# A change to a kernel

A Trainium2 kernel in Tile. Each change is traced through the code before it is run; then its result is given, and at the end why.

## The inputs

From the reference program:

~~~python
D_MODEL = 1024
BATCH = 1
SEQ = 1024
DEPTH = 1
W_SSM = 256
W_RWKV = 256
W_CONV = 256
W_FFT = 256
D_MIX = W_SSM + W_RWKV + W_CONV + W_FFT
D_IN_PROJ = W_SSM + 3 * W_RWKV + 3 * W_CONV + W_FFT
SSM_CH = 16
SSM_GROUPS = W_SSM // SSM_CH
SSM_STATE = 64
DT_MIN = 1e-3
DT_MAX = 1e-1
RWKV_HEAD = 64
RWKV_HEADS = W_RWKV // RWKV_HEAD
DECAY_LORA = 64
AAA_LORA = 64
GATE_LORA = 160
RWKV_DECAY_SCALE = math.exp(-0.5)
RWKV_GN_EPS = 64e-5
CONV_WIDTH = 3
FFT_GROUPS = 4
FFT_CH = W_FFT // FFT_GROUPS
D_FF = int(math.ceil(8 * D_MODEL / 3 / 256)) * 256
DEEPNORM_ALPHA = (2 * DEPTH) ** 0.25
DEEPNORM_BETA = (8 * DEPTH) ** -0.25
LN_EPS = 1e-5
kernel_name = 'hybrid_parallel_head_encoder'
_first_inputs = setup_inputs
_narrow_inputs = setup_inputs
~~~

The reference program's inputs, by name, type and shape:

~~~text
x: float32 [1, 1024, 1024]
ln0_g: float32 [1024]
ln0_b: float32 [1024]
w_in: float32 [1, 1024, 2048]
s5_lambda_re: float32 [1, 2, 16, 64]
s5_lambda_im: float32 [1, 2, 16, 64]
s5_log_dt: float32 [1, 2, 16]
s5_b_re: float32 [1, 16, 64, 16]
s5_b_im: float32 [1, 16, 64, 16]
s5_c_re: float32 [1, 2, 16, 16, 64]
s5_c_im: float32 [1, 2, 16, 16, 64]
s5_d: float32 [1, 16, 16]
s5_glu_w: float32 [1, 256, 256]
s5_glu_b: float32 [1, 256]
rwkv_mu_rkv: float32 [1, 2, 768]
rwkv_mu_w: float32 [1, 2, 1024]
rwkv_mu_a: float32 [1, 2, 1024]
rwkv_mu_g: float32 [1, 1024]
rwkv_w0: float32 [1, 2, 256]
rwkv_w1: float32 [1, 2, 1024, 64]
rwkv_w2: float32 [1, 2, 64, 256]
rwkv_a0: float32 [1, 2, 256]
rwkv_a1: float32 [1, 2, 1024, 64]
rwkv_a2: float32 [1, 2, 64, 256]
rwkv_g1: float32 [1, 1024, 160]
rwkv_g2: float32 [1, 160, 256]
rwkv_k_k: float32 [1, 256]
rwkv_k_a: float32 [1, 256]
rwkv_r_k: float32 [1, 4, 64]
rwkv_gn_g: float32 [1, 256]
rwkv_gn_b: float32 [1, 256]
conv_w: float32 [1, 3, 256]
w_out: float32 [1, 1024, 1024]
ln1_g: float32 [1, 1024]
ln1_b: float32 [1, 1024]
ffn_w1: float32 [1, 1024, 2816]
ffn_w3: float32 [1, 1024, 2816]
ffn_w2: float32 [1, 2816, 1024]
ln2_g: float32 [1, 1024]
ln2_b: float32 [1, 1024]
~~~

## The kernel

This version passes the check below. Parts that the changes do not touch are left out, as marked.

~~~python
import math
from contextlib import ExitStack
import numpy as np
import concourse.bacc as bacc
import concourse.bass as bass
import concourse.tile as tile
from concourse import mybir
from concourse.bass_utils import run_bass_kernel_spmd
from concourse.masks import make_identity
F32 = mybir.dt.float32
R = mybir.dt.float32r
I32 = mybir.dt.int32
AF = mybir.ActivationFunctionType
ALU = mybir.AluOpType
PSUM = bass.MemoryType.PSUM
DRAM = bass.MemoryType.DRAM
S = 1024
D = 1024
FF = 2816
NT = S // 128
NK = D // 128
NF = FF // 128
ALPHA = 2 ** 0.25
LN_EPS = 1e-5
GN_EPS = 64e-5
DECAY = math.exp(-0.5)
VEC = {}
# ... lines 28 to 32 left out
):
    VEC[_name] = (_n, _cols)
    _n += _cols
NVEC = _n
def pack(inp):
    f = lambda a: np.ascontiguousarray(np.asarray(a, np.float32))
    a = {k: np.asarray(v) for k, v in inp.items()}
    col = lambda v: v.reshape(-1, 128).T
    s5 = lambda v: v[0].transpose(0, 2, 1).reshape(128, 16)
    vec = np.concatenate([
        col(a["ln0_g"]), col(a["ln0_b"]), col(a["rwkv_mu_rkv"][0]), col(a["rwkv_w0"][0]),
        col(a["rwkv_a0"][0]), col(a["rwkv_k_k"][0]), col(a["rwkv_k_a"][0]), col(a["rwkv_r_k"][0]),
        col(a["rwkv_gn_g"][0]), col(a["rwkv_gn_b"][0]), col(a["conv_w"][0]), col(a["s5_glu_b"][0]),
        col(a["rwkv_mu_w"][0]), col(a["rwkv_mu_a"][0]), col(a["rwkv_mu_g"][0]),
        s5(a["s5_lambda_re"]), s5(a["s5_lambda_im"]), np.repeat(a["s5_log_dt"][0], 64, axis=0),
    ], axis=1)
    rows = np.stack([a["ln0_g"], a["ln0_b"], a["ln1_g"][0], a["ln1_b"][0], a["ln2_g"][0], a["ln2_b"][0]])
    w_in = a["w_in"][0].reshape(8, 128, 16, 128).transpose(2, 1, 0, 3).reshape(16, 128, 1024)
    lora = np.concatenate([a["rwkv_w1"][0][0], a["rwkv_a1"][0][0], a["rwkv_w1"][0][1], a["rwkv_a1"][0][1],
                           a["rwkv_g1"][0]], axis=1)
    lora = lora.reshape(8, 128, 416).transpose(1, 0, 2)
    z = np.zeros((64, 256), np.float32)
    la2 = np.stack([np.block([[a["rwkv_w2"][0][d], z], [z, a["rwkv_a2"][0][d]]]) for d in range(2)])
    g2 = np.concatenate([a["rwkv_g2"][0], np.zeros((96, 256), np.float32)]).reshape(2, 128, 256)
    bt = lambda v: np.concatenate([v[0].transpose(1, 0, 2).reshape(64, 256)] * 2)
    ct = lambda v: v[0].transpose(0, 3, 1, 2).reshape(128, 256)
    s5m = np.concatenate([bt(a["s5_b_re"]), bt(a["s5_b_im"]), ct(a["s5_c_re"]), ct(a["s5_c_im"])], axis=1)
    ff = lambda w: w[0].reshape(8, 128, NF, 128).transpose(2, 1, 0, 3).reshape(NF, 128, 1024)
    s = np.arange(512)
    ang = 2 * np.pi * ((s[:, None] * s[None, :]) % 1024) / 1024
    seq = np.stack([np.cos(ang), np.sin(ang)]) / 256.0
    seq = seq.reshape(2, 4, 128, 512)
    c = np.arange(64)
    ca = 2 * np.pi * ((c[:, None] * c[None, :]) % 64) / 64
    chan = np.stack([np.kron(np.eye(2), np.cos(ca)), np.kron(np.eye(2), np.sin(ca))])
    alt = np.where(np.arange(512) % 2 == 0, 1.0, -1.0) / 256.0
    lo = np.tril(np.ones((64, 64)))
    st = np.tril(np.ones((64, 64)), -1)
    masks = np.zeros((128, 4 * 64 + 2 * 1024 + 128))
    for d, (m_in, m_st) in enumerate(((lo, st), (lo.T, st.T))):
        masks[:, d * 64:d * 64 + 64] = np.tile(m_st.T, (2, 1))
        masks[:, 128 + d * 64:128 + d * 64 + 64] = np.tile(m_in.T, (2, 1))
    t = np.arange(1024)
    masks[:, 256:1280] = (t % 64 != 0)[None, :]
    masks[:, 1280:2304] = (t % 64 != 63)[None, :]
    masks[:, 2304:2432] = np.kron(np.eye(2), np.ones((64, 64)))
    return {
        "x": f(a["x"][0]), "vec": f(vec), "rows": f(rows), "w_in": f(w_in), "lora": f(lora),
        "la2": f(la2), "g2": f(g2), "s5m": f(s5m), "s5d": f(a["s5_d"][0].T), "glu": f(a["s5_glu_w"][0]),
        "w_out": f(a["w_out"][0].reshape(8, 128, 1024)), "w1": f(ff(a["ffn_w1"])), "w3": f(ff(a["ffn_w3"])),
        "w2": f(a["ffn_w2"][0].reshape(NF, 128, 1024)),
        "seq": f(seq), "chan": f(chan), "alt": f(np.stack([alt, alt])), "masks": f(masks),
    }
def run(g):
    for _ in g:
        pass
def weave(*parts):
    live = [[start, i, g] for i, (g, start) in enumerate(parts)]
    while live:
        w = min(live)
        try:
            w[0] += next(w[2])
        except StopIteration:
            live.remove(w)
class Trunk:
    def __init__(self, nc, tc, A, dbg=None):
        self.nc, self.tc, self.A, self.dbg = nc, tc, A, dbg
        self.uid = 0
        self.parts = ("s5", "fft", "conv", "rwkv", "out")
    def dump(self, name, ap):
        if self.dbg is not None:
            self.dbg(self.nc, name, ap)
    def name(self, s):
        self.uid += 1
        return f"{s}_{self.uid}"
    def v(self, name, i=0):
        return self.vec[:, VEC[name][0] + i:VEC[name][0] + i + 1]
    def mm3(self, out, whi, wlo, xhi, xlo, start, stop):
        mm = self.nc.tensor.matmul
        mm(out, whi, xhi, start=start, stop=False)
        mm(out, whi, xlo, start=False, stop=False)
        mm(out, wlo, xhi, start=False, stop=stop)
    def row_stats(self, pool, xt, n, eps, keep=None):
        nc = self.nc
        nch = (n + 511) // 512
        st = pool.tile([128, nch, 6], F32, tag="bnst", name=self.name("bnst"), bufs=2)
        for i in range(nch):
            nc.vector.bn_stats(out=st[:, i, :], in_=xt[:, i * 512:min(n, (i + 1) * 512)])
        mv = pool.tile([128, 2], F32, tag="bnmv", name=self.name("bnmv"), bufs=2)
        nc.vector.bn_aggr(out=mv, in_=st)
        r = pool.tile([128, 4], F32, tag="bnr", name=self.name("bnr"), bufs=2)
        if keep is not None:
            nc.vector.tensor_copy(out=keep[:, 0:1], in_=mv[:, 0:1])
            mean, rstd = keep[:, 0:1], keep[:, 1:2]
        else:
            mean, rstd = mv[:, 0:1], r[:, 0:1]
        ts = nc.vector.tensor_scalar
        nc.scalar.activation(out=r[:, 1:2], in_=mv[:, 1:2], func=AF.Sqrt, bias=self.eps[:, 1:2])
        nc.vector.reciprocal(out=r[:, 2:3], in_=r[:, 1:2])
        ts(out=r[:, 1:2], in0=mv[:, 1:2], scalar1=eps, scalar2=r[:, 2:3], op0=ALU.add, op1=ALU.mult)
        ts(out=r[:, 1:2], in0=r[:, 1:2], scalar1=r[:, 2:3], scalar2=-0.5, op0=ALU.mult, op1=ALU.mult)
        ts(out=rstd, in0=r[:, 1:2], scalar1=1.5, scalar2=r[:, 2:3], op0=ALU.add, op1=ALU.mult)
        return mean, rstd
    def rsqrt(self, out, v, t0, t1, eps):
        nc = self.nc
        nc.vector.tensor_scalar_add(t0, v, eps)
        nc.scalar.activation(out=t1, in_=t0, func=AF.Sqrt)
        nc.vector.reciprocal(out=out, in_=t1)
        nc.vector.tensor_tensor(out=t1, in0=out, in1=out, op=ALU.mult)
        nc.vector.tensor_tensor(out=t1, in0=t1, in1=t0, op=ALU.mult)
        nc.vector.tensor_scalar(out=t1, in0=t1, scalar1=-0.5, scalar2=1.5, op0=ALU.mult, op1=ALU.add)
        nc.vector.tensor_tensor(out=out, in0=out, in1=t1, op=ALU.mult)
    def t(self, tag, shape, name, dt=F32):
        return self.m.tile(shape, dt, tag=tag, name=self.name(name), bufs=2 if tag in ("WH", "WL") else 1)
    def ps(self, tag, shape, name):
        n = {"pj": 3, "fs": 2, "q": 3}[tag]
        return self.pp.tile(shape, F32, tag=tag, name=self.name(name), bufs=n)
    def build(self):
        tc = self.tc
        with tc.tile_pool(name="const", bufs=1) as cp, tc.tile_pool(name="dram", bufs=1, space=DRAM) as dp, \
                tc.tile_pool(name="hT", bufs=1, side="right") as hp:
            self.dp, self.cp, self.hp = dp, cp, hp
            self.consts(cp)
            self.hhi = hp.tile([128, NT, NK, 128], R, tag="HA", name="hhi")
            self.hlo = hp.tile([128, NT, NK, 128], R, tag="HB", name="hlo")
            with tc.tile_pool(name="m", bufs=1) as m, tc.tile_pool(name="mp", bufs=1, space=PSUM) as pp:
                self.m, self.pp = m, pp
                with ExitStack() as pools:
                    self.done = set()
                    def project():
                        for part in (self.fourier, self.s5_project, self.lora_project, self.rkv_project, self.conv):
                            yield from part()
                            self.done.add(part.__name__)
                    def mix():
                        with tc.tile_pool(name="s5s", bufs=1) as xp:
                            yield from self.s5(xp)
                        self.late = pools.enter_context(tc.tile_pool(name="late", bufs=1))
                        yield from self.until("rkv_project")
                        yield from self.rwkv_first()
                    self.start()
                    with ExitStack() as after:
                        for ins in self.norm_end:
                            after.enter_context(tc.issue_after(ins.ins))
                        weave((project(), 0), (mix(), 0))
                    self.rwkv()
                    self.raws = ["WR", "T7"]
                    self.out_proj()
                    self.ffn()
    def until(self, part):
        while part not in self.done:
            yield 1
    def consts(self, cp):
        nc, A = self.nc, self.A
        self.vec = cp.tile([128, NVEC], F32, name="vec")
        nc.scalar.dma_start(out=self.vec, in_=A["vec"])
        self.ident = cp.tile([128, 128], F32, name="ident")
        make_identity(nc, self.ident)
        self.ones = cp.tile([128, 128], F32, name="ones64")
        nc.scalar.dma_start(out=self.ones, in_=A["masks"][:, 2304:2432])
        self.mk = cp.tile([128, 256], F32, name="rkmask")
        nc.scalar.dma_start(out=self.mk, in_=A["masks"][:, 0:256])
        self.chan = cp.tile([128, 2, 128], F32, name="chan")
        nc.scalar.dma_start(out=self.chan, in_=A["chan"].rearrange("a p n -> p a n"))
        self.eps = cp.tile([128, 2], F32, name="eps")
        nc.vector.memset(self.eps[:, 0:1], 1e-12)
        nc.vector.memset(self.eps[:, 1:2], LN_EPS)
        self.st0 = cp.tile([128, NT, 2], F32, name="st0")
        self.omu = cp.tile([128, 12], F32, name="omu")
        o, n = VEC["mu_rkv"]
        nc.vector.tensor_scalar(out=self.omu, in0=self.vec[:, o:o + n], scalar1=-1.0, scalar2=1.0,
                                op0=ALU.mult, op1=ALU.add)
        self.hb0 = cp.tile([128, 8], F32, name="hb0")
        o = VEC["w0"][0]
        nc.vector.tensor_scalar_mul(self.hb0, self.vec[:, o:o + 8], 0.5)
        self.d_y = self.dp.tile([8, 128, S], F32, name="d_y")
        self.d_t = self.dp.tile([128, S], F32, name="d_t")
        self.d_u = self.dp.tile([2, 128, 8, 128], F32, name="d_u")
        self.d_g = self.dp.tile([2, 128, S], F32, name="d_g")
        self.d_b = self.dp.tile([2, 2, 128, S], F32, name="d_b")
        self.d_r = self.dp.tile([2, 128, 16, 64], F32, name="d_r")
        self.d_p = self.dp.tile([2, 2, 128, 16, 2, 64], F32, name="d_p")
    def norm0(self):
        nc, A = self.nc, self.A
        sp = self.m
        for t in range(NT):
            xt = self.t(f"P{t}" if t < 6 else f"T{t - 1}", [128, D], "xt")
            nc.sync.dma_start(out=xt, in_=A["x"][t * 128:(t + 1) * 128, :])
            mean, rstd = self.row_stats(sp, xt, D, LN_EPS, self.st0[:, t])
            xn = xt
            last = [nc.vector.tensor_scalar(out=xn, in0=xt, scalar1=mean, scalar2=rstd,
                                            op0=ALU.subtract, op1=ALU.mult)]
            hf = self.t(f"C{1 + t % 2}", [128, 8, 128], "hf")
            for q in range(2):
                ps = self.ps("pj", [128, 4, 128], "n0ps")
                for k in range(4):
                    nc.tensor.transpose(ps[:, k, :], xn[:, (4 * q + k) * 128:(4 * q + k + 1) * 128], self.ident)
                for k in range(4):
                    kt = 4 * q + k
                    af = nc.scalar.activation(out=hf[:, kt, :], in_=ps[:, k, :], func=AF.Identity,
                                              scale=self.v("ln0_g", kt), bias=self.v("ln0_b", kt))
            (nc.scalar.copy if t in (2, 5) else nc.vector.tensor_copy)(out=self.hhi[:, t], in_=hf)
            pl = nc.gpsimd.tensor_tensor(out=self.hlo[:, t], in0=hf, in1=self.hhi[:, t].bitcast(F32), op=ALU.subtract)
            self.norm_end = [last[0], af, pl]
            yield 4.5
    def start(self):
        norm = self.norm0()
        self.fz = [self.t(tag, [128, S], "fz") for tag in ("LA1", "T7")]
        z = [self.block(self.load(14 + b), lambda n, ps, b=b: self.nc.scalar.copy(
            out=self.fz[b][:, n * 512:(n + 1) * 512], in_=ps)) for b in range(2)]
        for i in range(4):
            next(norm)
        for b in range(2):
            next(z[b])
            next(norm)
            next(norm)
        run(norm)
        run(z[0])
        run(z[1])
    def s5_project(self):
        for b in range(2):
            uu = self.t("P4", [128, 8, 128], "s5uu")
            yield from self.block(self.load(b), lambda k, ps: self.nc.scalar.copy(
                out=uu[:, :, k * 64:(k + 1) * 64].rearrange("p j c -> p c j"),
                in_=ps.rearrange("p (c j) -> p c j", j=8)))
            self.nc.sync.dma_start(out=self.d_u[b], in_=uu)
    def split(self, raw):
        nc = self.nc
        hi = self.m.tile([128, NK, 128], R, tag="WH", name=self.name("wh"), bufs=2)
        lo = self.m.tile([128, NK, 128], R, tag="WL", name=self.name("wl"), bufs=2)
        nc.scalar.copy(out=hi, in_=raw)
        nc.gpsimd.tensor_tensor(out=lo, in0=raw, in1=hi.bitcast(F32), op=ALU.subtract)
        return hi, lo
    def load(self, cb):
        raw = self.t("WR", [128, NK, 128], "wraw")
        self.nc.sync.dma_start(out=raw, in_=self.A["w_in"][cb])
        return self.split(raw)
    def block(self, w, evac):
        hi, lo = w() if callable(w) else w
        for n in range(2):
            ps = self.ps("pj", [128, 512], "proj")
            r = slice(4 * n, 4 * n + 4)
            for k in range(NK):
                self.mm3(ps, hi[:, k, :], lo[:, k, :], self.hhi[:, r, k, :], self.hlo[:, r, k, :],
                         k == 0, k == NK - 1)
            evac(n, ps)
            yield 5.2
    def conv(self):
        nc = self.nc
        sl = lambda n: slice(n * 512, (n + 1) * 512)
        for b in range(2):
            cg = self.t("C1", [128, S], "cg")
            yield from self.block(self.load(10 + b), lambda n, ps: nc.scalar.copy(out=cg[:, sl(n)], in_=ps))
            z = self.t("C2", [128, S + 2], "cz")
            nc.gpsimd.memset(z[:, 0:1], 0.0)
            nc.gpsimd.memset(z[:, S + 1:S + 2], 0.0)
            yield from self.block(self.load(12 + b), lambda n, ps: nc.vector.tensor_tensor(
                out=z[:, 1 + n * 512:1 + (n + 1) * 512], in0=ps, in1=cg[:, sl(n)], op=ALU.mult))
            nc.scalar.mul(out=cg, in_=z[:, 1:S + 1], mul=self.v("conv_w", 2 + b))
            nc.vector.scalar_tensor_tensor(out=cg, in0=z[:, 0:S], scalar=self.v("conv_w", b), in1=cg,
# ... lines 292 to 294 left out
            yield from self.block(self.load(8 + b), lambda n, ps: nc.vector.tensor_tensor(
                out=cg[:, sl(n)], in0=ps, in1=cg[:, sl(n)], op=ALU.mult))
            nc.sync.dma_start(out=self.d_y[4 + b], in_=cg)
            self.dump(f"yc{b}", cg)
    def fourier(self):
# ... lines 300 to 305 left out
        for b in range(2):
# ... lines 307 to 312 left out
            e = self.m.tile([128, 6], F32, tag="fe", name=self.name("fe"))
# ... lines 314 to 322 left out
            yield 4
            pe = self.ps("fs", [128, 512], "fpe")
            nc.tensor.matmul(pe[:, 0:2], self.chan[:, 0], e[:, 0:2], start=True, stop=True)
            nc.vector.tensor_copy(out=ed, in_=pe[:, 0:2])
            zs = self.t("T6", [128, 2, 4, 128], "fzs")
            for i, src in enumerate((zp, zm)):
                pz = self.ps("fs", [128, 4, 128], "fpz")
                for j in range(4):
                    nc.tensor.matmul(pz[:, j, :], src[:, j * 128:(j + 1) * 128], self.chan[:, i], start=True, stop=True)
                nc.scalar.copy(out=zs[:, i], in_=pz)
            yield 5
            pa = self.ps("fs", [128, 512], "fpa")
            for j in range(4):
                nc.tensor.matmul(pa, zs[:, 0, j, :], tab(0, j), start=j == 0, stop=j == 3)
            nc.vector.scalar_tensor_tensor(out=a, in0=alt, scalar=ed[:, 0:1], in1=pa, op0=ALU.mult, op1=ALU.add)
            pb = self.ps("fs", [128, 512], "fpb")
            for j in range(4):
                nc.tensor.matmul(pb, zs[:, 1, j, :], tab(1, j), start=j == 0, stop=j == 3)
# ... lines 341 to 360 left out
    def exp(self, pool, out, x, n):
        nc = self.nc
        k = pool.tile([128, n], F32, tag="xk", name=self.name("xk"))
        r = pool.tile([128, n], F32, tag="xr", name=self.name("xr"))
        p = pool.tile([128, n], F32, tag="xp", name=self.name("xp"))
        ki = pool.tile([128, n], I32, tag="xi", name=self.name("xi"))
# ... lines 367 to 379 left out
    def s5(self, xp):
        yield from self.s5_small(xp)
        for b in range(2):
            yield from self.s5_tables(xp, b)
            yield from self.s5_run(xp, b)
        yield from self.s5_glu()
    def s5_small(self, xp):
        nc, A = self.nc, self.A
        G = 16
        ve, ga = nc.vector, nc.gpsimd
        vv = lambda n: self.vec[:, VEC[n][0]:VEC[n][0] + 16]
        small = lambda nm: xp.tile([128, G], F32, name="s5" + nm)
# ... lines 392 to 404 left out
        ve.tensor_scalar(out=t1, in0=t1, scalar1=-0.5, scalar2=math.pi / 2, op0=ALU.mult, op1=ALU.add)
        nc.scalar.activation(out=sn, in_=z, func=AF.Sin, scale=0.5)
        nc.scalar.activation(out=cs, in_=t1, func=AF.Sin)
        ve.tensor_tensor(out=ui, in0=sn, in1=cs, op=ALU.mult)
        ve.tensor_scalar_mul(ui, ui, 2.0)
        ve.tensor_tensor(out=ur, in0=sn, in1=sn, op=ALU.mult)
        ve.tensor_scalar(out=ur, in0=ur, scalar1=-2.0, scalar2=1.0, op0=ALU.mult, op1=ALU.add)
        pr = xp.tile([128, G, 9], F32, name="s5pr")
        pi = xp.tile([128, G, 9], F32, name="s5pi")
        w0 = xp.tile([128, G, 4], F32, name="s5w0")
        w1 = xp.tile([128, G, 4], F32, name="s5w1")
# ... lines 416 to 457 left out
        bb, cc, bq = ([x2[:, o + 512 * i + 256 * j:o + 512 * i + 256 * j + 256].rearrange("p (g h) -> p g h", g=G)
                       for j in range(2)] for i in range(3))
        self.bb, self.cc, self.bq = bb, cc, bq
# ... lines 461 to 467 left out
        qi = self.qi = [xp.tile([128, G, 8], F32, name=f"s5qin{i}") for i in range(2)]
        qo = self.qo = [xp.tile([128, G, 9], F32, name=f"s5qout{i}") for i in range(2)]
# ... lines 470 to 475 left out
        self.nq = xp.tile([128, G, 9], F32, name="s5nq")
        ga.tensor_scalar_mul(self.nq, qo[1], -1.0)
        dd = xp.tile([16, G], F32, name="s5dd")
        nc.scalar.dma_start(out=dd, in_=A["s5d"])
        self.dg = xp.tile([16, G, 16], F32, name="s5dg")
        ga.tensor_tensor(out=self.dg, in0=dd.unsqueeze(2).to_broadcast([16, G, 16]),
                         in1=self.ident[0:16, 0:16].unsqueeze(1).to_broadcast([16, G, 16]), op=ALU.mult)
    def s5_tables(self, xp, b):
        nc = self.nc
        G = 8
# ... lines 486 to 550 left out
    def s5_run(self, xp, b):
        nc = self.nc
        G = 8
        n = G * 128
        run = self.t("X1", [128, 4 * n], "s5run")
# ... lines 556 to 625 left out
    def gelu(self, t, out, x):
        nc = self.nc
        c = math.sqrt(2 / math.pi)
        nc.scalar.activation(out=t, in_=x, func=AF.Square)
        nc.vector.tensor_scalar(out=t, in0=t, scalar1=0.044715 * c, scalar2=c, op0=ALU.mult, op1=ALU.add)
        nc.vector.tensor_tensor(out=t, in0=x, in1=t, op=ALU.mult)
        nc.scalar.activation(out=t, in_=t, func=AF.Tanh)
        nc.vector.tensor_scalar(out=t, in0=t, scalar1=0.5, scalar2=0.5, op0=ALU.mult, op1=ALU.add)
        v = lambda a: a.rearrange("p g (i h) -> p g i h", i=8)
        nc.vector.tensor_tensor(out=out, in0=v(x), in1=v(t), op=ALU.mult)
    def s5_glu(self):
# ... lines 637 to 640 left out
        for b in range(2):
            for n in range(2):
# ... lines 643 to 646 left out
                sg = tmp[:, 512 + 512 * n:1024 + 512 * n]
                nc.scalar.activation(out=sg, in_=ps, func=AF.Sigmoid, bias=self.v("glu_b", b))
                nc.vector.tensor_tensor(out=sg, in0=sg, in1=self.yt[b][:, n * 512:(n + 1) * 512], op=ALU.mult)
                nc.sync.dma_start(out=self.d_y[b, :, n * 512:(n + 1) * 512], in_=sg)
                self.dump(f"ya{b}{n}", sg)
                yield 2
    def rkv_project(self):
        nc = self.nc
        self.p3 = []
        for i in range(6):
            t = self.t(f"P{i}", [128, S + 2], "p3")
            nc.gpsimd.memset(t[:, 0:1], 0.0)
            nc.gpsimd.memset(t[:, S + 1:S + 2], 0.0)
            yield from self.block(self.load(2 + i), lambda n, ps: nc.scalar.copy(
                out=t[:, 1 + n * 512:1 + (n + 1) * 512], in_=ps))
            self.p3.append(t)
    def lora_project(self):
        nc, A = self.nc, self.A
        self.la = []
        sl = lambda n: slice(n * 512, (n + 1) * 512)
        sl1 = lambda n: slice(1 + n * 512, 1 + (n + 1) * 512)
        def weights(c0, n, mus):
            raw = self.t("P3", [128, NK, 128], "lraw")
            nc.sync.dma_start(out=raw[:, :, :n], in_=A["lora"][:, :, c0:c0 + n])
            mw = self.t("P2", [128, NK, 128], "lmw")
            step = n // len(mus)
            for k in range(NK):
                for i, (mu, o) in enumerate(mus):
                    nc.vector.tensor_scalar_mul(mw[:, k, i * step:(i + 1) * step],
                                                raw[:, k, i * step:(i + 1) * step], self.v(mu, o + k))
            return raw, mw
        def padded(tag):
            t = self.t(tag, [128, S + 2], "lb")
            nc.gpsimd.memset(t[:, 0:1], 0.0)
            nc.gpsimd.memset(t[:, S + 1:S + 2], 0.0)
            return t
        for d in range(2):
# ... lines 684 to 688 left out
            yield from self.block(self.split(raw), lambda n, ps: nc.vector.tensor_tensor(
                out=la[:, sl(n)], in0=ps, in1=lb[:, 2 * d + n * 512:2 * d + (n + 1) * 512], op=ALU.add))
            nc.scalar.activation(out=la[0:64], in_=la[0:64], func=AF.Tanh)
            self.la.append(la)
        raw, mw = weights(256, 128, (("mu_g", 0),))
# ... lines 694 to 697 left out
        nc.gpsimd.tensor_tensor(out=raw, in0=raw, in1=mw, op=ALU.subtract)
        yield from self.block(self.split(raw), lambda n, ps: nc.vector.scalar_tensor_tensor(
            out=ga[:, sl(n)], in0=gb[:, sl(n)], scalar=0.5, in1=ps, op0=ALU.mult, op1=ALU.add))
        nc.scalar.activation(out=ga, in_=ga, func=AF.Sigmoid)
        raw, mw = weights(384, 32, (("mu_g", 0),))
        nc.gpsimd.memset(raw[:, :, 64:128], 0.0)
        nc.gpsimd.tensor_tensor(out=raw[:, :, 0:32], in0=raw[:, :, 0:32], in1=mw[:, :, 0:32], op=ALU.subtract)
        nc.gpsimd.tensor_copy(out=raw[:, :, 32:64], in_=mw[:, :, 0:32])
        lb = padded("P0")
        def evac(n, ps):
            nc.scalar.copy(out=lb[0:32, sl1(n)], in_=ps[32:64])
            nc.scalar.copy(out=gc[0:32, sl(n)], in_=ps[0:32])
        yield from self.block(self.split(raw), evac)
        nc.vector.tensor_tensor(out=gb[0:32], in0=lb[0:32, 0:S], in1=lb[0:32, 2:S + 2], op=ALU.add)
        nc.vector.scalar_tensor_tensor(out=gb[0:32], in0=gb[0:32], scalar=0.5, in1=gc[0:32],
                                       op0=ALU.mult, op1=ALU.add)
        nc.gpsimd.memset(gc, 0.0)
        nc.scalar.activation(out=gc[0:32], in_=gb[0:32], func=AF.Sigmoid)
        g2 = self.t("P3", [128, 2, 256], "g2")
        nc.sync.dma_start(out=g2, in_=A["g2"].rearrange("k p n -> p k n"))
        for b in range(2):
            gate = self.t(f"P{2 * b}", [128, S], "gate")
            for n in range(2):
                ps = self.ps("fs", [128, 512], "gps")
                nc.tensor.matmul(ps, g2[:, 0, b * 128:(b + 1) * 128], ga[:, sl(n)], start=True, stop=False)
                nc.tensor.matmul(ps, g2[:, 1, b * 128:(b + 1) * 128], gc[:, sl(n)], start=False, stop=True)
                nc.scalar.copy(out=gate[:, sl(n)], in_=ps)
                yield 2
            nc.sync.dma_start(out=self.d_g[b], in_=gate)
    def rwkv_first(self):
        nc, A = self.nc, self.A
        self.la2 = self.late.tile([128, 2, 512], F32, tag="MW", name="la2")
        nc.sync.dma_start(out=self.la2, in_=A["la2"].rearrange("d p n -> p d n"))
        self.rr, self.av, self.bk, self.dt, self.ak = ([None] * 2 for _ in range(5))
        rav = self.t("X1", [128, 2, 16, 3, 64], "rav")
        self.rr[0], self.av[0] = rav[:, :, :, 0, :], rav[:, :, :, 1:3, :]
        self.bk[0] = self.t("X2", [128, 2, 16, 2, 64], "bk")
        for d in range(2):
            yield from self.rk_prep(d)
        self.dt[0] = self.t("TT", [128, 16, 2, 128], "dt")
        yield from self.rk_inverse(0, self.t("T7", [128, 1024], "abd"), self.t("T5", [128, 1024], "dmn"))
    def rwkv(self):
        nc = self.nc
        ha = self.hp.tile([128, 8192], F32, tag="HA", name="ha")
        hb = self.hp.tile([128, 8192], F32, tag="HB", name="hb")
        self.rr[1] = ha[:, 4096:6144].rearrange("p (a c t) -> p a c t", a=2, c=16)
        self.av[1], self.bk[1] = (t[:, 0:4096].rearrange("p (a c s t) -> p a c s t", a=2, c=16, s=2)
                                  for t in (ha, hb))
        for dst, src in ((self.av, self.d_p[:, 0]), (self.bk, self.d_p[:, 1]), (self.rr, self.d_r)):
            for p in range(2):
                nc.sync.dma_start(out=dst[1][:, p], in_=src[p])
        self.dt[1] = hb[:, 4096:8192].rearrange("p (c h n) -> p c h n", c=16, h=2)
        self.rk_rings()
        weave((self.rk_scan(0), 0), (self.rk_inverse(1, ha[:, 6144:7168], ha[:, 7168:8192]), 0))
        weave((self.rk_scan(1), 0), (self.out_weights(), 0))
    def rk_prep(self, d):
        nc, A = self.nc, self.A
        stt, tt = nc.vector.scalar_tensor_tensor, nc.vector.tensor_tensor
        if d == 0:
            self.pl = self.cp.tile([64, 2, 16, 4], F32, name="pl")
        pl = self.pl[:, d]
        rm = self.t("T7", [128, S], "rmask")
        nc.sync.dma_start(out=rm, in_=A["masks"][:, 256 + d * 1024:1280 + d * 1024])
        ch = lambda t: t.rearrange("p (c t) -> p c t", t=64)
        sl = lambda n: slice(n * 512, (n + 1) * 512)
        tmp = self.t("TT", [128, 4, S], "prep")
        for p in range(2):
            o = 6 * d
            k, sg, aa, cs = (tmp[:, i] for i in range(4))
            sq = self.t("T6", [128, S], "sq")
            inv = sg
            if d == 0:
                r = self.rr[0][:, p]
                ah, v, bh, kh = (t[0][:, p, :, i, :] for t in (self.av, self.bk) for i in range(2))
            else:
                rows = [self.t("LA0", [128, S], "rr"), cs, aa, sq, inv]
                r, ah, v, bh, kh = (ch(x) for x in rows)
            def done(i):
                if d:
                    dst = self.d_p[p, (i - 1) // 2, :, :, (i - 1) % 2, :] if i else self.d_r[p]
                    nc.sync.dma_start(out=dst, in_=ch(rows[i]))
            def mix(i, dst):
                src = self.p3[2 * i + p]
                nc.scalar.mul(out=dst, in_=ch(src[:, 1:S + 1]), mul=self.omu[:, o + 2 * i + p:o + 2 * i + p + 1])
                stt(out=dst, in0=ch(src[:, 2 * d:2 * d + S]), scalar=self.v("mu_rkv", o + 2 * i + p), in1=dst,
                    op0=ALU.mult, op1=ALU.add)
            mix(1, ch(k))
            yield 1.3
            for w, dst, nm in ((0, sg, "w0"), (1, aa, "a0")):
                for n in range(2):
                    ps = self.ps("q", [128, 512], "pre")
                    nc.tensor.matmul(ps, self.la2[:, d, 256 * w + 128 * p:256 * w + 128 * p + 128],
                                     self.la[d][:, sl(n)], start=True, stop=True)
                    nc.scalar.activation(out=dst[:, sl(n)], in_=ps, func=AF.Tanh, scale=0.5,
                                         bias=self.hb0[:, 4 * w + 2 * d + p:4 * w + 2 * d + p + 1])
                nc.vector.tensor_scalar(out=dst, in0=dst, scalar1=0.5, scalar2=0.5, op0=ALU.mult, op1=ALU.add)
                yield 2.6
            rev = slice(None, None, -1) if d else slice(None)
            nc.vector.tensor_tensor_scan(out=cs[:, rev], data0=rm[:, rev], data1=sg[:, rev], initial=0.0,
                                         op0=ALU.mult, op1=ALU.add)
            pc = self.t("T5", [128, 16, 65], "pc")
            nc.gpsimd.memset(pc[:, :, 64 * d:64 * d + 1], 1.0)
            pin = pc[:, :, 1 - d:65 - d]
            pex = pc[:, :, d:64 + d]
            nc.scalar.activation(out=pin, in_=ch(cs), func=AF.Exp, scale=-DECAY)
            nc.scalar.activation(out=inv, in_=cs, func=AF.Exp, scale=DECAY)
            last = 0 if d else 64
            for h in range(2):
                nc.vector.tensor_copy(out=pl[:, :, 2 * p + h], in_=pc[64 * h:64 * h + 64, :, last])
            yield 4
            rn = cs
            nc.scalar.activation(out=sq, in_=k, func=AF.Square, scale=self.v("k_k", p))
            for n in range(2):
                ps = self.ps("q", [128, 512], "pre")
                nc.tensor.matmul(ps, self.ones, sq[:, sl(n)], start=True, stop=True)
                nc.scalar.activation(out=rn[:, sl(n)], in_=ps, func=AF.Ln, bias=self.eps[:, 0:1])
            nc.scalar.activation(out=rn, in_=rn, func=AF.Exp, scale=-0.5)
            yield 3
            kk = sq
            stt(out=kk, in0=k, scalar=self.v("k_k", p), in1=rn, op0=ALU.mult, op1=ALU.mult)
            stt(out=ah, in0=ch(kk), scalar=-1.0, in1=pex, op0=ALU.mult, op1=ALU.mult)
            done(1)
            nc.gpsimd.tensor_tensor(out=kk, in0=kk, in1=aa, op=ALU.mult)
            nc.gpsimd.tensor_tensor(out=bh, in0=ch(kk), in1=ch(inv), op=ALU.mult)
            done(3)
            mix(0, r)
            yield 3.5
            nc.vector.tensor_scalar(out=aa, in0=aa, scalar1=-1.0, scalar2=self.v("k_a", p), op0=ALU.add, op1=ALU.mult)
            stt(out=k, in0=aa, scalar=1.0, in1=k, op0=ALU.add, op1=ALU.mult)
            tt(out=kh, in0=ch(k), in1=ch(inv), op=ALU.mult)
            done(4)
            stt(out=ch(k), in0=r, scalar=self.v("r_k", p), in1=ch(k), op0=ALU.mult, op1=ALU.mult)
            nc.gpsimd.tensor_tensor(out=r, in0=r, in1=pin, op=ALU.mult)
            done(0)
            yield 4
            mix(2, v)
            done(2)
            for n in range(2):
                ps = self.ps("q", [128, 512], "pre")
                nc.tensor.matmul(ps, self.ones, k[:, sl(n)], start=True, stop=True)
                tt(out=ch(k[:, sl(n)]), in0=ch(ps), in1=v[:, 8 * n:8 * n + 8, :], op=ALU.mult)
            nc.sync.dma_start(out=self.d_b[d, p], in_=k)
            yield 3
    def rk_inverse(self, d, abds, dmn):
        nc, m = self.nc, self.m
        tt = nc.vector.tensor_tensor
        av, bk, dt = self.av[d], self.bk[d], self.dt[d]
        jb, tb = (1, 0) if d else (0, 1)
        ak = self.ak[d] = [self.t("WL" if d else f"LA{i}", [128, 8, 2, 64], "ak") for i in range(2)]
        abds = [abds[:, 512 * i:512 * i + 512].rearrange("p (c a h t) -> p c a h t", c=2, a=2, h=2) for i in range(2)]
        for t in abds:
            nc.gpsimd.memset(t, 0.0)
        tags = ("WH", "WH", "MW", "C1", "C2", "WR") if d else ("P0", "P1", "P2", "P3", "P4", "P5")
        eb = [self.t(tags[i], [128, 8, 128], "eb") for i in range(2)]
        for t in eb:
            nc.gpsimd.memset(t, 0.0)
        nc.gpsimd.memset(dt, 0.0)
        ad = (self.late if d else m).tile([128, 16, 2, 32], F32, tag=tags[2], name=f"ad{d}")
        strict = self.mk[64:128, 64 * d:64 * d + 64].unsqueeze(1).to_broadcast([64, 4, 64])
        for n in range(8):
            c = 14 - 2 * n if d else 2 * n
            abd = abds[n % 2]
            for h in range(2):
                r = slice(64 * h, 64 * h + 64)
                eng = nc.gpsimd if d and h else nc.vector
                eng.tensor_copy(out=abd[r, :, :, h, :],
                                in_=av[r, :, c:c + 2, 0, :].rearrange("p a c t -> p c a t"))
            ps = self.ps("fs", [128, 2, 4, 64], "pa")
            for e in range(2):
                for p in range(2):
                    nc.tensor.matmul(ps[:, e, 2 * p:2 * p + 2, :], bk[:, p, c + e].rearrange("p a t -> p (a t)"),
                                     abd[:, e, p].rearrange("p h t -> p (h t)"), start=True, stop=True)
            pu = ps.rearrange("p e (a h) t -> p (e a) h t", h=2)
            ao, ai = ak[c // 8], c % 8
            for h in range(2):
                tt(out=ao[64 * h:64 * h + 64, ai:ai + 2].rearrange("p e a t -> p (e a) t"), in0=pu[64:128, :, h, :],
                   in1=strict, op=ALU.mult)
                for b in range(2):
                    q, r = 64 * h + 32 * b, slice(32 * b, 32 * b + 32)
                    ac = nc.scalar.copy(out=ad[q:q + 32, c:c + 2].rearrange("p e a t -> p (e a) t"), in_=pu[r, :, h, r])
            for u in range(4):
                eng = nc.vector.tensor_copy if u % 2 else nc.scalar.copy
                dv = eng(out=eb[c // 8][32 * u:32 * u + 32, ai:ai + 2, 32 * u:32 * u + 32],
                         in_=ps[32 * jb:32 * jb + 32, :, u, 32 * tb:32 * tb + 32])
            self.marks = [ac, dv]
            yield 3
        ua = self.t(tags[3], [128, 32, 32], "ua")
        ti = self.t(tags[4], [128, 32, 32], "ti")
        pr = self.t(tags[5], [128, 31 * 32], "tpr")
        adu = ad.rearrange("p c a i -> p (c a) i")
        for g in range(8):
            ps = self.ps("fs", [32, 4, 128], "pt")
            for e in range(4):
                nc.tensor.transpose(ps[:, e, :], adu[:, :, 4 * g + e], self.ident)
            for q in range(4):
                eng = nc.scalar.copy if q % 2 else nc.vector.tensor_copy
                mark = eng(out=ua[32 * q:32 * q + 32, 4 * g:4 * g + 4, :], in_=ps[:, :, 32 * q:32 * q + 32])
                self.marks = [self.marks[1], mark]
            yield 1
        sg = -1 if d else 1
        nc.gpsimd.affine_select(out=ti, in_=ua, compare_op=ALU.is_ge, fill=0.0, base=0,
                                pattern=[[sg, 32], [-sg, 32]], channel_multiplier=0)
        nc.vector.memset(ti.rearrange("p i j -> p (i j)")[:, 0:1024:33], 1.0)
        uv, tv = (ua[:, ::-1, ::-1], ti[:, ::-1, ::-1]) if d else (ua, ti)
        for k in range(1, 31):
            n = 31 - k
            w = pr[:, :n * k].rearrange("p (i j) -> p i j", j=k)
            tt(out=w, in0=uv[:, k + 1:32, k:k + 1].to_broadcast([128, n, k]),
               in1=tv[:, k:k + 1, 0:k].to_broadcast([128, n, k]), op=ALU.mult)
            tt(out=tv[:, k + 1:32, 0:k], in0=tv[:, k + 1:32, 0:k], in1=w, op=ALU.add)
            yield 0.7
        for g in range(8):
            ps = self.ps("fs", [32, 4, 2, 2, 16, 2], "pt")
            for e in range(4):
                nc.tensor.transpose(ps[:, e].rearrange("p h b c a -> p (h b c a)"), ti[:, 4 * g + e, :], self.ident)
            for p in range(2):
                for b in range(2):
                    q = 64 * p + 32 * b
                    eng = nc.vector.tensor_copy if b and p else nc.scalar.copy
                    eng(out=dt[q:q + 32, :, :, q + 4 * g:q + 4 * g + 4],
                        in_=ps[:, :, :, b, :, p].rearrange("p e h c -> p c h e"))
            yield 1.5
        yield from self.rk_between(d, eb, jb, tb, tags, dmn)
    def rk_between(self, d, eb, jb, tb, tags, dmn):
        nc = self.nc
        dt, dn, mn = self.dt[d], dmn[:, 0:512], dmn[:, 512:1024]
        db = [self.t(tags[i], [128, 8, 128], "db") for i in (3, 5)]
        for t in db:
            nc.gpsimd.memset(t, 0.0)
        for u in range(4):
            p, h = u // 2, u % 2
            r, q, qt = slice(32 * u, 32 * u + 32), 64 * p + 32 * jb, 64 * p + 32 * tb
# ... lines 930 to 934 left out
        tn = self.late.tile([128, 512], F32, tag="TN", name=self.name("tn"))
        for lhs, src, dst in ((eb, dn, mn), (db, mn, tn)):
            for i in range(4):
                ps = self.ps("fs", [128, 4, 128], "pm")
                for e in range(4):
                    c = 4 * i + e
# ... lines 941 to 955 left out
    def rk_rings(self):
        nc = self.nc
        P = [self.t(f"P{i}", [128, 1024], "ring") for i in range(6)] + [self.t("T7", [128, 1024], "ring")]
# ... lines 959 to 972 left out
    def rk_scan(self, d):
# ... lines 974 to 984 left out
        def rows(n, c):
            zt, rh, vb, cm, rbd = self.zt[n % 3], self.rh[n % 3], self.vb[n % 2], self.cm[n % 2], self.rbd[n % 2]
            ps = self.ps("pj", [128, 4, 128], "pt4")
            for p in range(2):
                nc.tensor.transpose(ps[:, p, :], av[:, p, c].rearrange("p s t -> p (s t)"), self.ident)
# ... lines 990 to 1002 left out
        def inner(n, c):
            rh, vb, cm, rbd = self.rh[n % 3], self.vb[n % 2], self.cm[n % 2], self.rbd[n % 2]
            ps = self.ps("q", [128, 2, 64], "px")
            for p in range(2):
                nc.tensor.matmul(ps[64 * p:64 * p + 64], ak[c // 8][:, c % 8, p, :], vb[:, p, :], start=True, stop=True)
            nc.scalar.copy(out=cm[:, :, 64:128], in_=ps)
            ps = self.ps("pj", [128, 4, 64], "par")
            for p in range(2):
                nc.tensor.matmul(ps[:, 2 * p:2 * p + 2, :], bk[:, p, c].rearrange("p s t -> p (s t)"),
                                 rbd[:, p].rearrange("p h t -> p (h t)"), start=True, stop=True)
            tt(out=rh[:, :, 64:128], in0=ps, in1=incl, op=ALU.mult)
        def solve(n, c):
            zt, cm = self.zt[n % 3], self.cm[n % 2]
            ps = self.ps("q", [128, 2, 128], "pz")
            for h in range(2):
                nc.tensor.matmul(ps[:, h, :], dt[:, c, h, :], cm[:, h, :], start=True, stop=True)
            nc.scalar.copy(out=zt[0:64, 0:2], in_=ps[0:64])
            nc.scalar.copy(out=zt[0:64, 2:4], in_=ps[64:128])
        def effect(n, c):
            zt, rh, o2 = self.zt[n % 3], self.rh[n % 3], self.o2[n % 2]
            ps = self.ps("pj", [128, 4, 128], "po")
            for u in range(4):
                nc.tensor.matmul(ps[:, u, :], zt[:, u, :], rh[:, u, :], start=True, stop=True)
            nc.scalar.copy(out=o2[64:128], in_=ps[64:128])
            tt(out=o2[0:64, :, 0:64], in0=ps[0:64, :, 0:64], in1=eye, op=ALU.add)
            for h in range(2):
                tt(out=hv(o2)[0:64, :, h, 64:128], in0=hv(ps)[0:64, :, h, 64:128],
                   in1=rr[64 * h:64 * h + 64, :, c, :], op=ALU.add)
# ... lines 1031 to 1053 left out
    def rk_out(self, t):
        nc = self.nc
        tt = nc.vector.tensor_tensor
        lt = lambda tag, shape, n=1: self.late.tile(shape, F32, tag=tag, name=self.name(tag), bufs=n)
# ... lines 1058 to 1072 left out
        tt(out=y, in0=y, in1=b(st[:, 0]), op=ALU.subtract)
        nc.scalar.activation(out=sq, in_=y, func=AF.Square, scale=0.125)
        yield 1.5
        nc.vector.reduce_sum(out=st[:, 1], in_=sq, axis=mybir.AxisListType.X)
        self.rsqrt(st[:, 2], st[:, 1], st[:, 3], st[:, 4], GN_EPS)
        tt(out=y, in0=y, in1=b(st[:, 2]), op=ALU.mult)
        yield 2
        ps = self.ps("fs", [128, 2, 128], "pgn")
        for p in range(2):
            nc.tensor.transpose(ps[:, p, :], yt[:, p * 128:(p + 1) * 128], self.ident)
# ... lines 1083 to 1088 left out
    def split_to(self, hi, lo, raw, eng=None):
        nc = self.nc
        nc.scalar.copy(out=hi, in_=raw)
        (eng or nc.gpsimd).tensor_tensor(out=lo, in0=raw, in1=hi.bitcast(F32), op=ALU.subtract)
    def out_weights(self):
        nc = self.nc
        a = self.t("X1", [128, 3, 2, D], "owa", R)
        b = self.t("X2", [128, 2, 2, D], "owb", R)
        c = [(self.t(x, [128, D], "owc", R), self.t(y, [128, D], "owc", R))
             for x, y in (("WH", "WH"), ("LA0", "LA1"), ("C1", "C2"))]
        self.wo8 = [(x[:, i, 0], x[:, i, 1]) for x, n in ((a, 3), (b, 2)) for i in range(n)] + c
        for k in range(8):
            raw = self.t("WR", [128, D], "oraw") if k % 2 else self.late.tile([128, D], F32, tag="MW", name=f"oraw{k}")
            nc.sync.dma_start(out=raw, in_=self.A["w_out"][k])
            self.split_to(*self.wo8[k], raw)
            yield 4
    def raw(self, name):
        self.raws = self.raws[1:] + self.raws[:1]
        return self.t(self.raws[0], [128, D], name)
    def row_load(self, out, i):
        self.nc.scalar.dma_start(out=out, in_=self.A["rows"][i:i + 1, :].to_broadcast([128, D]))
    def out_proj(self):
# ... lines 1111 to 1113 left out
        self.hhi = self.hp.tile([128, NT, NK, 128], R, tag="HA", name="yhi")
        self.hlo = self.hp.tile([128, NT, NK, 128], R, tag="HB", name="ylo")
# ... lines 1116 to 1126 left out
        def residual(t):
            ht = self.acc[t]
            nc.vector.tensor_scalar(out=ht, in0=ht, scalar1=self.st0[:, t, 0:1], scalar2=self.st0[:, t, 1:2],
                                    op0=ALU.subtract, op1=ALU.mult)
            nc.gpsimd.tensor_tensor(out=ht, in0=ht, in1=g0, op=ALU.mult)
            tt(out=ht, in0=ht, in1=b0, op=ALU.add)
        def load(t):
            raw = self.raw("yraw").rearrange("p (k s) -> p k s", k=8)
            nc.sync.dma_start(out=raw, in_=self.d_y[:, :, t * 128:(t + 1) * 128].rearrange("k p s -> p k s"))
            self.split_to(self.hhi[:, t], self.hlo[:, t], raw, nc.vector if t > 5 else None)
        def product(t):
            for n in range(2):
                ps = self.ps("pj", [128, 512], "ops")
                sl = slice(n * 512, (n + 1) * 512)
                for i, k in enumerate(order):
                    self.mm3(ps, self.hhi[:, t, k, :], self.hlo[:, t, k, :], self.wo8[k][0][:, sl],
                             self.wo8[k][1][:, sl], i == 0, i == 7)
                tt(out=self.acc[t][:, sl], in0=ps, in1=self.acc[t][:, sl], op=ALU.add)
        def norm(t):
            ht = self.acc[t]
            mean, rstd = self.row_stats(self.m, ht, D, LN_EPS)
            nc.vector.scalar_tensor_tensor(out=ht, in0=ht, scalar=mean, in1=g1, op0=ALU.subtract, op1=ALU.mult)
            nc.vector.scalar_tensor_tensor(out=ht, in0=ht, scalar=rstd, in1=b1, op0=ALU.mult, op1=ALU.add)
        def turn(t):
            ht = self.acc[t]
            for q in range(2):
                ps = self.ps("fs", [128, 4, 128], "ot")
                for k in range(4):
                    kt = 4 * q + k
                    nc.tensor.transpose(ps[:, k, :], ht[:, kt * 128:(kt + 1) * 128], self.ident)
                self.split_to(self.hhi[:, t, 4 * q:4 * q + 4], self.hlo[:, t, 4 * q:4 * q + 4], ps, nc.vector)
            nc.scalar.mul(out=ht, in_=ht, mul=ALPHA)
# ... lines 1159 to 1174 left out
    def ff_weights(self, f):
        nc, A = self.nc, self.A
        if f == 0:
# ... lines 1178 to 1180 left out
            w += [self.late.tile([128, D], R, tag="MW", name="fw3h"), self.t("T7", [128, D], "fw3l", R)]
# ... lines 1182 to 1191 left out
    def ff_weights2(self, f):
        if f == 0:
            self.gbuf = self.t("X1", [128, 3, 2, S], "fg", R)
            self.fa = self.t("C1", [128, 2, 512], "fa")
        tag = ("WH", "LA", "WL")[f % 3]
        w = [self.t(tag if tag != "LA" else f"LA{i}", [128, D], "fw2", R) for i in range(2)]
        raw = self.raw("w2r")
        self.nc.sync.dma_start(out=raw, in_=self.A["w2"][f])
        self.split_to(*w, raw)
        self.f2[f] = w
        self.fg[f] = [self.gbuf[:, f % 3, i] for i in range(2)]
    def s1(self, f, n):
        nc = self.nc
        if f == 0 and n == 1:
            self.fps = 0
        ps = [self.ps(tag, [128, 512], "f") for tag in ("fs", "q")]
        r = slice(4 * n, 4 * n + 4)
        for i in range(2):
# ... lines 1210 to 1217 left out
        hi, lo = (x[:, n * 512:(n + 1) * 512] for x in self.fg[f])
        nc.scalar.activation(out=a, in_=ps[0], func=AF.Silu)
        nc.vector.tensor_tensor(out=a, in0=ps[1], in1=a, op=ALU.mult)
        self.split_to(hi, lo, a, nc.vector)
    def s2(self, fs, tiles):
        nc = self.nc
        for t in tiles:
            ts = slice(t * 128, (t + 1) * 128)
            for n in range(2):
                sl = slice(n * 512, (n + 1) * 512)
                ps = self.ps("pj", [128, 512], "f2")
                for i, f in enumerate(fs):
                    (ghi, glo), (whi, wlo) = self.fg[f], self.f2[f]
                    self.mm3(ps, ghi[:, ts], glo[:, ts], whi[:, sl], wlo[:, sl], i == 0, i == len(fs) - 1)
                nc.vector.tensor_tensor(out=self.acc[t][:, sl], in0=ps, in1=self.acc[t][:, sl], op=ALU.add)
            if fs[-1] == NF - 1:
                self.ff_out(t)
    def ff_out(self, t):
        nc = self.nc
        o = self.acc[t]
        mean, rstd = self.row_stats(self.m, o, D, LN_EPS)
        nm = self.m.tile([128, 1], F32, tag="bnn", name=self.name("bnn"), bufs=2)
        nc.vector.scalar_tensor_tensor(out=nm, in0=mean, scalar=-1.0, in1=rstd, op0=ALU.mult, op1=ALU.mult)
        nc.scalar.activation(out=o, in_=o, func=AF.Identity, scale=rstd, bias=nm)
        h = slice(0, 512), slice(512, 1024)
        for eng, sl in ((nc.vector, h[0]), (nc.gpsimd, h[1])):
            eng.tensor_tensor(out=o[:, sl], in0=o[:, sl], in1=self.g2[:, sl], op=ALU.mult)
            eng.tensor_tensor(out=o[:, sl], in0=o[:, sl], in1=self.b2[:, sl], op=ALU.add)
        nc.sync.dma_start(out=self.A["out"][t * 128:(t + 1) * 128, :], in_=o)
    def ffn(self):
# ... lines 1248 to 1254 left out
        self.b2 = self.late.tile([128, D], F32, tag="MW", name="b2")
# ... lines 1256 to 1272 left out
def kernel(**inputs):
    arrays = pack(inputs)
    nc = bacc.Bacc("TRN2", target_bir_lowering=False, num_devices=1)
    A = {k: nc.dram_tensor(k, a.shape, mybir.dt.from_np(a.dtype), kind="ExternalInput").ap()
         for k, a in arrays.items()}
    A["out"] = nc.dram_tensor("out", (S, D), F32, kind="ExternalOutput").ap()
    with tile.TileContext(nc, schedule_with_timeline_sim=True) as tc:
        tr = Trunk(nc, tc, A)
        tr.build()
    r = run_bass_kernel_spmd(nc, [arrays], core_ids=[0])
    return r.results[0]["out"].reshape(1, S, D)
~~~

## The check

Each version is built for the chip and then run in the instruction-level simulator with its race detector on. The run must end, and the outputs must be finite and agree with the reference within bounds. A version can fail by a data race, a semaphore race, a deadlock, NaN or inf, wrong values, a read of memory that it has not written, or a refusal by the build. The simulator fills memory that was never written with NaN and refuses most reads of bytes that still belong to an earlier tile. Tile gives a tile its slot at its first write; tiles of one tag take their slots in the order in which the code first writes them, while other ready work may be reordered; a deadlock over slots is found when the kernel is built.

## Change 1, to the kernel above

~~~diff
--- before.py
+++ after.py
@@ -810,8 +810,7 @@
             for n in range(2):
                 ps = self.ps("q", [128, 512], "pre")
                 nc.tensor.matmul(ps, self.ones, sq[:, sl(n)], start=True, stop=True)
-                nc.scalar.activation(out=rn[:, sl(n)], in_=ps, func=AF.Ln, bias=self.eps[:, 0:1])
-            nc.scalar.activation(out=rn, in_=rn, func=AF.Exp, scale=-0.5)
+                nc.gpsimd.tensor_scalar(out=rn[:, sl(n)], in0=ps, scalar1=1e-12, scalar2=-0.5, op0=ALU.add, op1=ALU.pow)
             yield 3
             kk = sq
             stt(out=kk, in0=k, scalar=self.v("k_k", p), in1=rn, op0=ALU.mult, op1=ALU.mult)
~~~

### Trace

1. The diff has one hunk, in `rk_prep`, inside the `for n in range(2)` loop after the `self.ones` matmul. Two lines go: the per-half `nc.scalar.activation(... func=AF.Ln, bias=self.eps[:, 0:1])`, which reads `ps` and writes `rn[:, sl(n)]`, and the full-width `AF.Exp` with `scale=-0.5`. One line comes: `nc.gpsimd.tensor_scalar(out=rn[:, sl(n)], in0=ps, scalar1=1e-12, scalar2=-0.5, op0=ALU.add, op1=ALU.pow)`. Buffers touched: PSUM tag "q" (3 slots, [128, 512] F32, one 2 KiB bank each), and `rn`, which is `cs = tmp[:, 3]` in tag "TT". No tag, shape or semaphore is added by hand.

2. Arithmetic first. The old pair computes exp(-0.5 · ln(ps + 1e-12)), since `nc.vector.memset(self.eps[:, 0:1], 1e-12)` fills the bias column. That equals (ps + 1e-12)^(-0.5). The new line adds 1e-12 and then raises to -0.5, the same function. `ps` is a sum of squares over a 64-row block of `self.ones`, so it is not negative unless rounding of zeros intervenes; with squares all non-negative the base is at least 1e-12 and the power at most 1e6. Values do not change beyond rounding, and no NaN arises from the formula.

3. Shapes and indices. For n = 0, `sl(0)` is columns 0 to 511; for n = 1, columns 512 to 1023. `ps` is [128, 512] and `rn[:, sl(n)]` is [128, 512], both F32. Together the two trips fill all 1024 columns of `rn` before `stt(out=kk, in0=k, ..., in1=rn, ...)` reads them. Coverage closes: nothing in `rn` is left as old `cs` data at that read.

4. Overwrite order on `cs`. Does the new write destroy `cs` while it is still wanted? The readers of `cs` are the two activations `out=pin, in_=ch(cs)` and `out=inv, in_=cs`, both on ScalarE. Formerly the writer of `rn` was on ScalarE too; it would now be on GpSimd, so the ordering becomes cross-engine. These are tile accesses tracked by Tile, which inserts the semaphores for a write after a read. No race follows from the move.

5. Operand legality for the engine. What memory does `in0=ps` lie in? `ps = self.ps("q", [128, 512], "pre")` calls `self.pp.tile(...)`, and `pp` is opened with `tc.tile_pool(name="mp", bufs=1, space=PSUM)`. So `in0` is a PSUM tile, written by `nc.tensor.matmul(ps, self.ones, sq[:, sl(n)], start=True, stop=True)`. The instruction is issued as `nc.gpsimd.tensor_scalar`, with the engine named outright. The Trainium skill's "PSUM — Partial Sum Buffer" states that GpSimd has no PSUM read or write port and that a GpSimd operation with a PSUM operand fails the verifier of the compiler back end.

6. Could the engine be changed on the way? Engine choice is made only for `nc.any`; here the engine is fixed by `nc.gpsimd`. Do other GpSimd instructions in the printed code read PSUM? In `split_to`, called with `ps` from `turn`, the argument `eng` is `nc.vector`, so the subtraction goes to VectorE. In `norm0` the GpSimd subtraction reads `hf` and `self.hhi`, both in SBUF. In `rk_inverse`, the `eng = nc.gpsimd if d and h` copy reads `av`, in SBUF or `ha`. The evacuations from PSUM that are printed go through ScalarE or VectorE. The new line is the exception, and it meets the rule at its first trip: d = 0, p = 0, n = 0.

7. Neighbours. The preceding matmul finishes its group with `start=True, stop=True` into its own bank, and the next "q" tile is another slot. After the removal, `self.eps[:, 0:1]` has no printed reader left, which is harmless. Later GpSimd work (`kk * aa`, `bh`) reads SBUF only. The constants 1e-12 and -0.5 are immediates, so no new tile must be filled. The Trainium skill does not say whether GpSimd has a power operation, but the finding does not need it.

8. Weighing. Formula, coverage and ordering close. The one fault is a PSUM operand on GpSimd, certain on every schedule because it depends only on the named engine and the pool of `ps`. It is met while the kernel is built, before any value is computed, so no numerical or race outcome can come first. The forecast is a refusal by the build.

Verdict before the run: the build refuses it (chance of passing: 3 in 100).

### Result

The version was refused by the build.

~~~text
AssertionError: tensor_scalar on nc.gpsimd: op0=add and op1=pow must each be one of bypass, add, subtract, mult, max, min, is_equal, is_gt, is_ge, is_le, is_lt, the Pool engine's TENSOR_SCALAR op set (neuron-cc: NCC_IXCG966 "Instruction engine check failed (Pool)"; a bit-vector op pair is a Vector-engine-only form there, NCC_IBIR766). not_equal and the bit-vector ops run on nc.vector.tensor_scalar; divide, pow, mod and abs_max on neither engine's tensor_scalar
  line 94, in weave: w[0] += next(w[2])
  line 171, in mix: yield from self.rwkv_first()
  line 736, in rwkv_first: yield from self.rk_prep(d)
  line 813, in rk_prep: nc.gpsimd.tensor_scalar(out=rn[:, sl(n)], in0=ps, scalar1=1e-12, scalar2=-0.5, op0=ALU.add, op1=ALU.pow)
~~~

## Trying a fix

The message refuses the pair `op0=ALU.add`, `op1=ALU.pow` of `nc.gpsimd.tensor_scalar` at line 813, reached from `rwkv_first` at line 736, so at the first trip, d = 0, p = 0, n = 0. Add is in the listed set; pow is not, and the message denies it to `nc.vector.tensor_scalar` too. The trace's step 5 found a different fault of the same line, `in0=ps` in PSUM, which this message never reaches. The added line brings both. A repair has to read PSUM from ScalarE or VectorE and form (ps + 1e-12)^(-0.5) without pow in a `tensor_scalar`. Moving the line to VectorE would cure only the operand. A `Sqrt` activation with bias `self.eps[:, 0:1]`, then `nc.vector.reciprocal`, keeps the change's aim: each half gets its inverse root directly, with no `Ln` and `Exp` pair. No other printed line uses pow.

~~~diff
--- before.py
+++ after.py
@@ -811,5 +811,6 @@
                 ps = self.ps("q", [128, 512], "pre")
                 nc.tensor.matmul(ps, self.ones, sq[:, sl(n)], start=True, stop=True)
-                nc.gpsimd.tensor_scalar(out=rn[:, sl(n)], in0=ps, scalar1=1e-12, scalar2=-0.5, op0=ALU.add, op1=ALU.pow)
+                nc.scalar.activation(out=rn[:, sl(n)], in_=ps, func=AF.Sqrt, bias=self.eps[:, 0:1])
+                nc.vector.reciprocal(out=rn[:, sl(n)], in_=rn[:, sl(n)])
             yield 3
             kk = sq
~~~

Both forms are already used in `row_stats`, and `Sqrt` reads PSUM legally. The base is at least 1e-12, so the root is at least 1e-6 and its reciprocal stays finite. Each half is overwritten in place element by element, and Tile orders the two engines. No tile or slot is added. What remains is the unrefined `Sqrt` table's error, which should stay near that of the old pair, and a schedule shifted by the table switches. A pass is likely. Chance of passing: 91 in 100.

The patched version passed the check.

The run confirms that with the pow line gone the kernel builds and its values stay within bounds; the patched version was not run on a chip. The patch cures the fault, operand included, and `rn` still receives the inverse root without the `Ln` and `Exp` pair. It gives up the move to GpSimd: ScalarE still takes the root, and VectorE gains the reciprocal. The run does not measure the error of the unrefined `Sqrt`.

## Why change 1 failed

The deciding rule is the message's own: both operations of a `tensor_scalar` on `nc.gpsimd` must come from the Pool engine's set. Before the change, ScalarE formed the power as `Ln` and `Exp`, from an engine that may read PSUM.

The operand breaks a second rule, that GpSimd has no access to PSUM. No run shows that refusal, because the operation check came first.

On a chip. The build refuses this version, so no program exists and nothing reaches a chip.

The trace in hindsight. The forecast of a refusal by the build came true, but by a cause other than the reported one: step 5 rested on the PSUM operand, while the message objects to `op1=pow`. The right line and the build stage were named. Step 8 is false in "The one fault is a PSUM operand on GpSimd": the line has two, and the pow operation is the one met first. Step 7 raised that doubt and left it with "the finding does not need it"; the message settles it for `tensor_scalar`. The PSUM fault of step 5 holds by the skill page, though no run shows it, and the patched version lacks it because ScalarE reads `ps`. The power bound of 1e6 and the column ranges recount correctly.

To carry over. When an instruction is written for `nc.gpsimd` or moved to it, check each of `op0` and `op1` against that engine's set for that instruction, and check whether any operand lies in PSUM.
